# A change to a kernel

A Trainium2 kernel in Tile. Each change is traced through the code before it is run; then its result is given, and at the end why.

## The inputs

From the reference program:

~~~python
D_MODEL = 1024
BATCH = 1
SEQ = 1024
DEPTH = 1
D_CONV = D_MODEL
CONV_WIDTH = 3
HEAD_DIM = 64
HEADS_PER_GROUP = 8
DILATED_GROUPS = ((128, 1), (512, 4), (2048, 16))
N_ATTN_HEADS = HEADS_PER_GROUP * len(DILATED_GROUPS)
D_ATTN = N_ATTN_HEADS * HEAD_DIM
D_ATTN_OUT = HEADS_PER_GROUP * HEAD_DIM
BLOCK = 128
ROT_DIM = HEAD_DIM // 4
ROPE_THETA = 500000.0
PEER_HEADS = 8
PEER_N_KEYS = 128
PEER_N_EXPERTS = PEER_N_KEYS * PEER_N_KEYS
PEER_TOPK = 16
PEER_D_HALF = 128
PEER_D_QUERY = 2 * PEER_D_HALF
PEER_CHUNK = 128
RMS_EPS = 1e-6
kernel_name = "hybrid_gatedconv_dilatedattn_peer"
_drawn_inputs = setup_inputs
def setup_inputs(seed: int = 0) -> dict:
    key = jax.random.key(seed)
    ks = jax.random.split(key, 16)
    f32 = jnp.float32
    d_in = 3 * D_CONV + 3 * D_ATTN + 2 * D_MODEL
    x = jax.random.normal(ks[0], (BATCH, SEQ, D_MODEL), f32)
    offset = jax.random.randint(ks[1], (BATCH, 1), 0, 1024, dtype=jnp.int32)
    positions = (offset + jnp.arange(SEQ, dtype=jnp.int32)[None, :]).astype(jnp.int32)
    norm_mix = 1.0 + 0.01 * jax.random.normal(ks[2], (DEPTH, D_MODEL), f32)
    w_in = jax.random.normal(ks[3], (DEPTH, D_MODEL, d_in), f32) * D_MODEL ** -0.5
    conv_w = jax.random.normal(ks[4], (DEPTH, CONV_WIDTH, D_CONV), f32) * CONV_WIDTH ** -0.5
    w_conv_out = jax.random.normal(ks[5], (DEPTH, D_CONV, D_MODEL), f32) * D_CONV ** -0.5
    w_attn_out = jax.random.normal(ks[6], (DEPTH, D_ATTN_OUT, D_MODEL), f32) * D_ATTN_OUT ** -0.5
    gate_bias = 0.01 * jax.random.normal(ks[7], (DEPTH, 2, D_MODEL), f32)
    w_out = jax.random.normal(ks[8], (DEPTH, D_MODEL, D_MODEL), f32) * D_MODEL ** -0.5
    norm_ffn = 1.0 + 0.01 * jax.random.normal(ks[9], (DEPTH, D_MODEL), f32)
    peer_w_query = jax.random.normal(ks[10], (DEPTH, D_MODEL, PEER_HEADS * PEER_D_QUERY), f32) * D_MODEL ** -0.5
    peer_sub_keys = jax.random.normal(ks[11], (DEPTH, PEER_HEADS, 2, PEER_N_KEYS, PEER_D_HALF), f32) * PEER_D_HALF ** -0.5
    peer_down = jax.random.normal(ks[12], (DEPTH, PEER_N_EXPERTS, D_MODEL), f32) * D_MODEL ** -0.5
    peer_up = jax.random.normal(ks[13], (DEPTH, PEER_N_EXPERTS, D_MODEL), f32) * PEER_HEADS ** -0.5
    final_norm = 1.0 + 0.01 * jax.random.normal(ks[14], (D_MODEL,), f32)
    return {"x": x, "positions": positions, "norm_mix": norm_mix, "w_in": w_in,
            "conv_w": conv_w, "w_conv_out": w_conv_out, "w_attn_out": w_attn_out,
            "gate_bias": gate_bias, "w_out": w_out, "norm_ffn": norm_ffn,
            "peer_w_query": peer_w_query, "peer_sub_keys": peer_sub_keys,
            "peer_down": peer_down, "peer_up": peer_up, "final_norm": final_norm}
def setup_inputs(seed=0):
    import zlib
    import numpy as np
    out = dict(_drawn_inputs(seed))
    spreads = {}
    factors = {'norm_mix': 8.796,
     'gate_bias': 24.18,
     'norm_ffn': 200.0,
     'final_norm': 188.709,
     'w_attn_out': 4.257}
    for name, (base, spread) in spreads.items():
        noise = np.random.default_rng([zlib.crc32(name.encode()), seed]).standard_normal(out[name].shape)
        drawn = base * np.exp(spread * noise) if base else spread * noise
        out[name] = __import__('jax').numpy.asarray(drawn.astype(out[name].dtype))
    for name, factor in factors.items():
        out[name] = (out[name] * factor).astype(out[name].dtype)
    return out
~~~

## The kernel

This version passes the check below. Parts that the changes do not touch are left out, as marked.

~~~python
from contextlib import ExitStack
import concourse.bass as bass
import concourse.tile as tile
from concourse import mybir
from concourse.masks import make_identity
from concourse._compat import with_exitstack
F32 = mybir.dt.float32
F32R = mybir.dt.float32r
I32 = mybir.dt.int32
U32 = mybir.dt.uint32
AF = mybir.ActivationFunctionType
ALU = mybir.AluOpType
AX = mybir.AxisListType
PSUM = bass.MemoryType.PSUM
P = 128
T = 1024
TH = 512
D = 1024
KD = D // P
EPS = 1e-6
NEG = -1.0e30
LOW = -3.0e38
TWO_PI_1 = 6.28125
TWO_PI_2 = 1.935307179586476925286767e-3
MAGIC = 12582912.0
QUEUE = 'gpsimd'
BIGS = 10
ROWS = 4
TC = 32
NB = 4
PACE_B = 2.0
PACE_D = 2.0
PACE_C = 2.0
RATE_G = 0.75
STORED = 10
HOLD = 4
RAWS = 4
HILO = 2
LO_A = 1
LO_T = 3
LO_S = 0
LO_B = 0
SUBS = ((1, 2), (1, 1))
LO_D = 2
LO_C = 4
MODES = "pd"
OBUF = 4
GATES = 4
AFTER = 4
AT_P = 0
CHOOSE = (0, 1, 2, 3)
XT = (1,)
ORDER = (0, 1, 2, 3)
TILES = (4, 5, 6, 7, 1)
STB = 2
GXB = 2
AT3 = 0
UPS = 6
HELD = 6
PJ = 3
KVB = 1
FILL = ((0, 0, 0, 0), (1, 1, 1, 1), (1, 1, 1, 1))
@with_exitstack
def hybrid_layer(ctx, tc, x, xT, pos, rotc, norm_mix, w_proj, w_v, conv_w, w_conv_out, w_attn_out,
                 gate_bias, w_out, norm_ffn, w_query, sub_keys, down, down_t, up, final_norm, out):
    nc = tc.nc
    V, S, G, PE = nc.vector, nc.scalar, nc.gpsimd, nc.tensor
    SIDE = getattr(nc, QUEUE)
    const = ctx.enter_context(tc.tile_pool(name="const", bufs=1))
    m8 = ctx.enter_context(tc.tile_pool(name="m8", bufs=BIGS))
    wp = ctx.enter_context(tc.tile_pool(name="wp", bufs=2))
    gt = ctx.enter_context(tc.tile_pool(name="gt", bufs=ROWS))
    ex = ctx.enter_context(tc.tile_pool(name="ex", bufs=1))
    pj = ctx.enter_context(tc.tile_pool(name="pj", bufs=PJ, space=PSUM))
    psc = ctx.enter_context(tc.tile_pool(name="psc", bufs=2, space=PSUM))
    ppt = ctx.enter_context(tc.tile_pool(name="ppt", bufs=5 - PJ, space=PSUM))
    ppv = ctx.enter_context(tc.tile_pool(name="ppv", bufs=1, space=PSUM))
    dram = ctx.enter_context(tc.tile_pool(name="dram", bufs=1, space=bass.MemoryType.DRAM))
    mix = ExitStack()
    w2k = mix.enter_context(tc.tile_pool(name="w2k", bufs=2))
    sm = mix.enter_context(tc.tile_pool(name="sm", bufs=2))
    def big(name):
        return m8.tile([P, 4, TH], F32, tag="big", name=name)
    def bigr(name):
        return m8.tile([P, 4, TH], F32R, tag="big", name=name)
    ident = const.tile([P, P], F32, name="ident")
    make_identity(nc, ident)
    ones = const.tile([P, P], F32, name="ones")
    V.memset(ones, 1.0)
    diff = w2k.tile([P, P], F32, tag="t0", name="diff")
    G.iota(diff, pattern=[[1, P]], base=0, channel_multiplier=-1, allow_small_or_imprecise_dtypes=True)
    band = const.tile([P, 2, P], F32, name="band")
    V.tensor_scalar(band[:, 0], diff, 0.0, NEG, op0=ALU.is_lt, op1=ALU.mult)
    V.tensor_scalar(band[:, 1], diff, 0.0, NEG, op0=ALU.is_gt, op1=ALU.mult)
    di = w2k.tile([P, P], I32, tag="t1", name="di")
    G.iota(di, pattern=[[1, P]], base=P, channel_multiplier=-1)
    V.tensor_scalar(di, di, 3, None, op0=ALU.bitwise_and)
    V.tensor_copy(diff, di)
    comb = const.tile([P, 2, P], F32, name="comb")
    V.tensor_scalar(comb[:, 0], diff, 0.0, NEG, op0=ALU.not_equal, op1=ALU.mult)
    V.tensor_tensor(comb[:, 1], comb[:, 0], band[:, 1], op=ALU.min)
    io16 = const.tile([P, 16], F32, name="io16")
    G.iota(io16, pattern=[[1, 16]], base=0, channel_multiplier=0, allow_small_or_imprecise_dtypes=True)
    sel = const.tile([P, 4, P], F32, name="sel")
    G.iota(sel, pattern=[[-2, 4], [-1, 2], [0, 64]], base=0, channel_multiplier=1,
           allow_small_or_imprecise_dtypes=True)
    V.tensor_scalar(sel, sel, 0.0, None, op0=ALU.is_equal)
    rc = const.tile([P, 2], F32, name="rc")
    nc.sync.dma_start(rc, rotc)
    nmix = const.tile([P, KD], F32, name="nmix")
    nc.sync.dma_start(nmix, norm_mix)
    cw = const.tile([P, KD, 3], F32, name="cw")
    nc.sync.dma_start(cw, conv_w)
    gb = const.tile([P, 2, KD], F32, name="gb")
    nc.sync.dma_start(gb, gate_bias)
    halfpi = const.tile([P, 1], F32, name="halfpi")
    V.memset(halfpi, 1.5707963267948966)
    carry = const.tile([P, KD, 2], F32, name="carry")
    V.memset(carry, 0.0)
    iota = const.tile([P, P], F32, name="iota")
    G.iota(iota, pattern=[[1, P]], base=0, channel_multiplier=0, allow_small_or_imprecise_dtypes=True)
    qp = sm.tile([P, 4, 2, TH], F32, bufs=1, name="qp")
    for e in range(2):
        G.memset(qp[64 - 64 * e:128 - 64 * e, :, e], 0.0)
    u_d = dram.tile([P, KD, TH], F32, name="u_d")
    r_d = dram.tile([2, P, TH], F32, name="r_d")
    st_d = dram.tile([2, TH, 16], F32, name="st_d")
    k0_d = dram.tile([P, 4, P], F32, name="k0_d")
    v0_d = dram.tile([P, TH], F32, name="v0_d")
    kv_d = dram.tile([2, 2, P, 4, TH], F32, name="kv_d")
    h1_d = dram.tile([T, D], F32, name="h1_d")
    u2_d = dram.tile([T, D], F32, name="u2_d")
    y_d = dram.tile([2, KD, P, TH], F32, name="y_d")
    s_d = dram.tile([3, P, 16, P], F32, name="s_d")
    a_d = dram.tile([STORED, P, NB, TH], F32, name="a_d")
    g_d = dram.tile([(TH + len(XT) * P) // TC, P, P, TC], F32, name="g_d")
    def row_scale(src):
        g = wp.tile([P, D], F32, tag="raw", bufs=RAWS, name="grow")
        nc.sync.dma_start(g, src.to_broadcast([P, D]))
        return g
    wcount = [0]
    def weights(src, n=8, lo_dve=0):
        raw = wp.tile([P, n, D // n], F32, tag="raw", bufs=RAWS, name="raw")
        nc.sync.dma_start(raw, src)
        hi = wp.tile([P, n, D // n], F32R, tag="hi", bufs=HILO, name="hi")
        S.copy(hi, raw)
        lo = wp.tile([P, n, D // n], F32R, tag="lo", bufs=HILO, name="lo")
        wcount[0] += 1
        e = V if lo_dve and wcount[0] % lo_dve == 0 else G
        e.tensor_tensor(lo, raw, hi.bitcast(F32), op=ALU.subtract)
        return hi, lo
    def bank(b, name):
        if b < PJ:
            return pj.tile([P, TH], F32, tag="pj", name=name)
        return psc.tile([P, TH], F32, tag="sc", name=name)
    def mm3(ps, l, r, first, last):
        PE.matmul(ps, l[0], r[0], start=first, stop=False)
        PE.matmul(ps, l[0], r[1], start=False, stop=False)
        PE.matmul(ps, l[1], r[0], start=False, stop=last)
    def split(hi, lo, src, eng=None):
        S.copy(hi, src)
        (eng or V).tensor_tensor(lo, src, hi.bitcast(F32), op=ALU.subtract)
    def project(w, act, nk=KD, cols=slice(0, TH)):
        ps = pj.tile([P, TH], F32, tag="pj", name="ps")[:, 0:cols.stop - cols.start]
        for k in range(nk):
            mm3(ps, (w[0][:, k], w[1][:, k]), (act[0][k][:, cols], act[1][k][:, cols]), k == 0, k == nk - 1)
        return ps
    def wide(name, width, dt=F32):
        n = 4 * TH // width
        tiles = [m8.tile([P, n, width], dt, tag="big", name=f"{name}{a}") for a in range(KD // n)]
        return [t[:, a:] for t in tiles for a in range(n)]
    def row(t):
        return [a[:, 0] for a in t]
    def rstd_of(y, ss, t1):
        V.tensor_scalar(ss, ss, 1.0 / D, EPS, op0=ALU.mult, op1=ALU.add)
        S.sqrt(t1, ss)
        V.reciprocal(y, t1)
        V.tensor_tensor(t1, y, y, op=ALU.mult)
        V.tensor_tensor(t1, t1, ss, op=ALU.mult)
        V.tensor_scalar(t1, t1, -0.5, 1.5, op0=ALU.mult, op1=ALU.add)
        V.tensor_tensor(y, y, t1, op=ALU.mult)
    def tokrow(tiles, tt):
        return tiles[tt // 2].rearrange("p a b -> p (a b)")[:, (tt % 2) * D:(tt % 2) * D + D]
    result = {}
    picked = []
    done = []
    def natural(t, g):
        if g == 0:
            return t
        return t.rearrange("p (r i) -> p i r", r=4)
    def token_order(t, g):
        if g == 0:
            return t
        return t.rearrange("p (i r) -> p i r", r=4)
    def squares(pss, k, src):
        sq = w2k.tile([P, TH], F32, tag="t0", name="sq")
        S.activation(sq, src, AF.Square)
        PE.matmul(pss, ones, sq, start=(k == 0), stop=(k == KD - 1))
    def normed(hi, lo, k, src, rs, eng=None):
        u = w2k.tile([P, TH], F32, tag="t0", name="u")
        V.scalar_tensor_tensor(u, src, nmix[:, k:k + 1], rs, op0=ALU.mult, op1=ALU.mult)
        split(hi, lo, u, eng)
    def angles(Sn, Cn, tt, t0):
        pi = w2k.tile([P, TH], I32, tag="t1", name="pi")
        nc.sync.dma_start(pi, pos[:, t0:t0 + TH].to_broadcast([P, TH]))
        ang = w2k.tile([P, TH], F32, tag=tt, bufs=1 if tt == "t2" else 2, name="ang")
        V.tensor_copy(ang, pi)
        V.tensor_scalar(ang, ang, rc[:, 0:1], None, op0=ALU.mult)
        nn = w2k.tile([P, TH], F32, tag="t1", name="nn")
        V.tensor_scalar(nn, ang, 0.15915494309189535, MAGIC, op0=ALU.mult, op1=ALU.add)
        V.tensor_scalar(nn, nn, MAGIC, None, op0=ALU.subtract)
        V.scalar_tensor_tensor(ang, nn, -TWO_PI_1, ang, op0=ALU.mult, op1=ALU.add)
        V.scalar_tensor_tensor(ang, nn, -TWO_PI_2, ang, op0=ALU.mult, op1=ALU.add)
        V.tensor_scalar(ang, ang, 3.1415925, -3.1415925, op0=ALU.min, op1=ALU.max)
        S.activation(Sn, ang, AF.Sin)
        V.tensor_scalar(Sn, Sn, rc[:, 1:2], None, op0=ALU.mult)
        S.activation(ang, ang, AF.Abs)
        S.activation(Cn, ang, AF.Sin, bias=halfpi, scale=-1.0)
    def begin():
        xh = [big("xh0"), big("xh1")]
        for a in range(4):
            nc.sync.dma_start(xh[a // 2][:, 2 * (a % 2):2 * (a % 2) + 2], xT[:, 2 * a:2 * a + 2, 0:TH])
        pss = pj.tile([P, TH], F32, tag="pj", name="pss")
        for k in range(KD):
            squares(pss, k, xh[k // 4][:, k % 4])
        rs = w2k.tile([P, TH], F32, tag="Sn", bufs=1, name="rs")
        t1 = w2k.tile([P, TH], F32, tag="t1", name="t1")
        ss = w2k.tile([P, TH], F32, tag="t2", bufs=1, name="ss")
        V.tensor_copy(ss, pss)
        rstd_of(rs, ss, t1)
        uhi, ulo = row(wide("uhi", TH, F32R)), row(wide("ulo", TH, F32R))
        for k in range(KD):
            normed(uhi[k], ulo[k], k, xh[k // 4][:, k % 4], rs)
        Sn = w2k.tile([P, TH], F32, tag="Sn", bufs=1, name="Sn")
        Cn = w2k.tile([P, TH], F32, tag="Cn", bufs=1, name="Cn")
        angles(Sn, Cn, "t2", 0)
        result["in", 0] = ((uhi, ulo), rotary(Sn, Cn))
    def prepare():
        pss = pj.tile([P, TH], F32, tag="pj", name="pss")
        for c in range(4):
            raw = wp.tile([P, 2, TH], F32, tag="raw", bufs=RAWS, name="rawx")
            nc.sync.dma_start(raw, xT[:, 2 * c:2 * c + 2, TH:T])
            for k in range(2):
                squares(pss, 2 * c + k, raw[:, k])
            yield
        ss = w2k.tile([P, TH], F32, tag="x0", name="ss")
        V.tensor_copy(ss, pss)
        rs = w2k.tile([P, TH], F32, tag="x1", name="rs")
        t1 = w2k.tile([P, TH], F32, tag="t1", name="t1")
        rstd_of(rs, ss, t1)
        for c in range(4):
            raw = wp.tile([P, 2, TH], F32, tag="raw", bufs=RAWS, name="rawx")
            nc.sync.dma_start(raw, xT[:, 2 * c:2 * c + 2, TH:T])
            for k in range(2):
                V.scalar_tensor_tensor(raw[:, k], raw[:, k], nmix[:, 2 * c + k:2 * c + k + 1], rs,
                                       op0=ALU.mult, op1=ALU.mult)
            nc.sync.dma_start(u_d[:, 2 * c:2 * c + 2], raw)
            if c % 2:
                yield
        Sn = w2k.tile([P, TH], F32, tag="x0", name="Sn")
        Cn = w2k.tile([P, TH], F32, tag="x0", name="Cn")
        angles(Sn, Cn, "x1", TH)
        nc.sync.dma_start(r_d[0], Sn)
        nc.sync.dma_start(r_d[1], Cn)
    def prologue():
        uhi, ulo = wide("uhi", TH, F32R), wide("ulo", TH, F32R)
        for k in range(0, KD, 2):
            raw = wp.tile([P, 2, TH], F32, tag="raw", bufs=RAWS, name="rawx")
            nc.sync.dma_start(raw, u_d[:, k:k + 2])
            split(uhi[k][:, 0:2], ulo[k][:, 0:2], raw, G)
        Sn = w2k.tile([P, TH], F32, tag="Sn", bufs=1, name="Sn")
        Cn = w2k.tile([P, TH], F32, tag="Cn", bufs=1, name="Cn")
        nc.sync.dma_start(Sn, r_d[0])
        nc.sync.dma_start(Cn, r_d[1])
        result["in", 1] = ((row(uhi), row(ulo)), rotary(Sn, Cn))
    def rotary(Sn, Cn):
        swap = [8 * (k ^ 1) + j for k in range(4) for j in range(8)]
        def rotate(rows, g):
            raw = w2k.tile([P, TH], F32, tag="t0", name="rraw")
            for e in range(2):
                for hp in range(4):
                    nc.sync.dma_start(raw[64 * e + 16 * hp:64 * e + 16 * hp + 16], rows[e][:, hp])
            sw = w2k.tile([P, TH], F32, tag="t1", name="sw")
            V.stream_shuffle(sw, raw, swap)
            V.tensor_tensor(natural(raw, g), natural(raw, g), token_order(Cn, g), op=ALU.mult)
            V.tensor_tensor(natural(sw, g), natural(sw, g), token_order(Sn, g), op=ALU.mult)
            V.tensor_tensor(raw, raw, sw, op=ALU.add)
            for e in range(2):
                for hp in range(4):
                    nc.sync.dma_start(rows[e][:, hp], raw[64 * e + 16 * hp:64 * e + 16 * hp + 16])
        return rotate
    def mixer(half):
        t0 = half * TH
        U, rotate = result["in", half]
        uhi, ulo = U
        lo_dve = LO_B if half else LO_A
        fill = list(range(KD))
        def conv(c):
            pc = project(weights(w_proj[8 + c], lo_dve=lo_dve), U)
            cg = w2k.tile([P, TH], F32, tag="t0", name="cg")
            S.copy(cg, pc)
            px = project(weights(w_proj[16 + c], lo_dve=lo_dve), U)
            xc = w2k.tile([P, TH], F32, tag="t1", name="xc")
            S.copy(xc, px)
            z = w2k.tile([P, TH + 2], F32, tag="t2", bufs=1, name="z")
# ... lines 306 to 308 left out
            cv = w2k.tile([P, TH], F32, tag="t0", name="cv")
# ... lines 310 to 314 left out
            bg = w2k.tile([P, TH], F32, tag="t1", name="bg")
# ... lines 316 to 320 left out
        N = []
        st0 = sm.tile([P, 4, 2, 8], F32, tag="st0", bufs=1, name="st0")
        stats = sm.tile([P, 3, 4, 2, 8], F32, tag="stats", bufs=1, name="stats")
        for g in range(3):
# ... lines 325 to 344 left out
                        def tok(u):
                            a = u[k]
                            if g == 0:
                                return a[:, b * P:b * P + P]
                            return a.rearrange("p (i r) -> p r i", r=4)[:, b]
# ... lines 350 to 358 left out
            for hp in range(4):
                q_t = qp[:, hp]
                if half == 1:
                    kp = sm.tile([P, TH], F32, tag="kp", bufs=KVB, name="kp")
                    vp = sm.tile([P, 4, P], F32, tag="vp", bufs=KVB, name="vp")
# ... lines 364 to 370 left out
                pv = ppv.tile([P, 4, P], F32, tag="pv", name="pv")
                for b2, e in ((0, 0), (0, 1), (2, 0), (2, 1)):
# ... lines 373 to 383 left out
                    sc = psc.tile([P, 2, 2, P], F32, tag="sc", name="sc")
                    pm = w2k.tile([P, 2, 2, P], F32, tag="x0", name="pm")
                    mx = sm.tile([P, 2], F32, tag="mx", bufs=3, name="mx")
                    pt = ppt.tile([P, 2, 2, P], F32, tag="pt", name="pt")
                    pts = w2k.tile([P, 2, 2, P], F32, tag="x1", name="pts")
                    for j in range(2):
                        bs = slice((b2 + j) * P, (b2 + j) * P + P)
                        if prev[j]:
                            PE.matmul(sc[:, j, 0], q_t[:, e, bs], prev[j][0], start=True, stop=True)
                        PE.matmul(sc[:, j, 1], q_t[:, e, bs], k_t[:, hp, bs], start=True, stop=True)
                    for j in range(2):
                        o = 0 if prev[j] else 1
                        V.tensor_tensor_reduce(out=pm[:, j, o:], in0=sc[:, j, o:], in1=mask[:, o:], scale=1.0,
                                               scalar=LOW, op0=ALU.add, op1=ALU.max, accum_out=mx[:, j:j + 1])
                    V.tensor_scalar(nm[:, b2:b2 + 2, h], mx, -0.125, None, op0=ALU.mult)
                    for j in range(2):
# ... lines 400 to 403 left out
                        for c in range(o, 2):
                            PE.transpose(pt[:, j, c], pm[:, j, c], ident)
                        S.copy(pts[:, j, o:], pt[:, j, o:])
                        if prev[j]:
                            PE.matmul(pv[pr, b], prev[j][1], pts[:, j, 0], start=True, stop=False)
                        PE.matmul(pv[pr, b], v_t[:, b, vs], pts[:, j, 1], start=not prev[j], stop=True)
                yield 6.0 * (1 + half) / 2
                pvf = pv.rearrange("p b i -> p (b i)")
                if g == 0:
                    S.copy(n_t[:, hp], pvf)
                else:
                    S.copy(token_order(n_t[:, hp], g), natural(pvf, g))
                if half and CHOOSE[g]:
                    advance(CHOOSE[g], 9)
                if half == 0 and g == AT_P:
                    for _ in range(2):
                        next(second, None)
# ... lines 421 to 432 left out
                    nc.sync.dma_start(kv_d[g - 1, 1], v_t)
        for _ in second:
            pass
        aw = [w2k.tile([P, TH], F32, tag=t, bufs=1, name=f"aw_{t}") for t in ("Sn", "Cn", "t2")]
        for g in range(3):
            G.memset(aw[g], 0.0)
        low = sm.tile([P, 4, 8], F32, tag="low", bufs=1, name="low")
        wt = sm.tile([P, 3, 4, 8], F32, tag="wt", bufs=1, name="wt")
        lw = sm.tile([P, 3, 4, 8], F32, tag="lw", bufs=1, name="lw")
        nms, lls = stats[:, :, :, 0], stats[:, :, :, 1]
        each = low[:, None].to_broadcast([P, 3, 4, 8])
        V.tensor_tensor(low, nms[:, 0], nms[:, 1], op=ALU.min)
        V.tensor_tensor(low, low, nms[:, 2], op=ALU.min)
        V.tensor_tensor(wt, each, nms, op=ALU.subtract)
        S.activation(wt, wt, AF.Exp)
        V.tensor_tensor(lw, wt, lls, op=ALU.mult)
        V.tensor_tensor(low, lw[:, 0], lw[:, 1], op=ALU.add)
        V.tensor_tensor(low, low, lw[:, 2], op=ALU.add)
        V.reciprocal(low, low)
        V.tensor_tensor(wt, wt, each, op=ALU.mult)
        for g in range(3):
            ps = psc.tile([P, TH], F32, tag="sc", name="pst")
            for r in range(4):
                PE.transpose(ps[:8, r * P:r * P + P], wt[:, g, r], ident)
            S.copy(token_order(aw[g][:8], 1), natural(ps[:8], 1))
        ohi, olo = bigr("ohi"), bigr("olo")
        for hp in range(4):
            acc = w2k.tile([P, TH], F32, tag="t0", name="oacc")
            for g in range(3):
                pb = psc.tile([P, TH], F32, tag="sc", name="pb")
                PE.matmul(pb, sel[:, hp], aw[g], start=True, stop=True)
                if g == 0:
                    V.tensor_tensor(acc, N[g][:, hp], pb, op=ALU.mult)
                else:
                    tt = w2k.tile([P, TH], F32, tag="t1", name="ott")
                    V.tensor_tensor(tt, N[g][:, hp], pb, op=ALU.mult)
                    V.tensor_tensor(acc, acc, tt, op=ALU.add)
            split(ohi[:, hp], olo[:, hp], acc)
            yield 3.0
        while fill:
            yield from conv(fill.pop(0))
        O = ([ohi[:, hp] for hp in range(4)], [olo[:, hp] for hp in range(4)])
        def cuts(tiles, n):
            k = len(tiles) // n
            return [tiles[a:a + k] for a in range(0, len(tiles), k)]
        fronts = cuts(list(range(4)), SUBS[half][0])
        sgs = [[None, None] for _ in fronts]
        opened = [gates(half, U, tiles, sg) for tiles, sg in zip(fronts, sgs)]
        for n_f, tiles in enumerate(fronts):
            yield from opened[n_f]
            mm = {}
            yield from merge(half, O, tiles, sgs[n_f], mm)
            for some in cuts(tiles, SUBS[half][1]):
                after = iter(())
                if half == 0 and some[-1] == 3:
                    prologue()
                    after = result["next"] = mixer(1)
                elif n_f + 1 < len(fronts) and some[-1] == tiles[-1]:
                    after = opened[n_f + 1]
                yield from tail(half, some, mm, some[0] - tiles[0], after)
    def gates(half, U, tiles, sg):
        W = len(tiles) * P
        cols = slice(tiles[0] * P, tiles[0] * P + W)
        lo_dve = LO_B if half else LO_T if tiles[0] else LO_A
        for j in (1, 0):
            sg[j] = row(wide(f"sg{j}", W))
            for c in range(KD):
                pg = project(weights(w_proj[48 + 8 * j + c], lo_dve=lo_dve), U, cols=cols)
                S.activation(sg[j][c], pg, AF.Sigmoid, bias=gb[:, j, c:c + 1])
                yield 5.3
    def merge(half, O, tiles, sg, mm):
        nt = len(tiles)
        W = nt * P
        cols = slice(tiles[0] * P, tiles[0] * P + W)
        lo_dve = LO_B if half else LO_T if tiles[0] else LO_A
        for c in range(KD):
            raw = wp.tile([P, 4, P], F32, tag="raw", bufs=RAWS, name="rawa")
            nc.sync.dma_start(raw, w_attn_out[c])
            hi = wp.tile([P, 4, P], F32R, tag="hi", bufs=HILO, name="hia")
            lo = wp.tile([P, 4, P], F32R, tag="lo", bufs=HILO, name="loa")
            split(hi, lo, raw, G)
            pa = project((hi, lo), O, 4, cols=cols)
            ya = w2k.tile([P, TH], F32, tag="x1", name="ya")[:, 0:W]
# ... lines 516 to 520 left out
        for c in range(0, KD, ny):
            yf = wp.tile([P, ny, W], F32, tag="raw", bufs=RAWS, name="yf")
            nc.sync.dma_start(yf, y_d[half, c:c + ny, :, cols].rearrange("c p t -> p c t"))
            split(yhi[c][:, 0:ny], ylo[c][:, 0:ny], yf)
        Y = (row(yhi), row(ylo))
        mg = sg[0]
        for c in range(KD):
            py = project(weights(w_conv_out[c], lo_dve=lo_dve), Y, cols=slice(0, W))
            ys = w2k.tile([P, TH], F32, tag="x0", name="ys")[:, 0:W]
# ... lines 530 to 538 left out
    def tail(half, tiles, mm, off, after):
        t0 = half * TH
        nt = len(tiles)
        W = nt * P
        lo_dve = LO_B if half else LO_T if tiles[0] else LO_S
        mhi, mlo = mm[0], mm[1]
        def tokens(name):
            t = [big(f"{name}{a}") for a in range(nt // 2)]
            return [t[a // 2].rearrange("p a b -> p (a b)")[:, (a % 2) * D:(a % 2) * D + D] for a in range(nt)]
        h1 = tokens("h1")
# ... lines 549 to 568 left out
        for a in range(nt):
            st = sm.tile([P, 3], F32, tag="st", name="st")
# ... lines 571 to 578 left out
        for k in range(KD):
            ps = pj.tile([P, TH], F32, tag="pj", name="pst2")[:, 0:W]
# ... lines 581 to 587 left out
        s_t = [m8.tile([P, 16, P], F32, tag="big", name=f"s_t{t}") for t in kept]
        first = choose(lambda hc: s_t[0][:, hc], False, picked, V) if half == 0 and kept else iter(())
        for hc in range(16):
            if hc % 4 == 0:
                sk = w2k.tile([P, 4, P], F32, tag="x0", name="sk")
                nc.sync.dma_start(sk, sub_keys[hc // 4])
            pq = project(weights(w_query[hc], lo_dve=lo_dve), U2, cols=slice(0, W))
            qt = w2k.tile([P, TH], F32, tag="x1", name="qt")[:, 0:W]
            S.copy(qt, pq)
            pk = psc.tile([P, 4, P], F32, tag="sc", name="pk")
# ... lines 598 to 601 left out
            if sent:
                others = w2k.tile([P, 3, P], F32, tag="t0", name="others")[:, 0:len(sent)]
# ... lines 604 to 612 left out
    def choose(column, last, picks, eng=G):
        tv = ex.tile([P, 16, 16], F32, tag="tv", name="tv")
        ti = ex.tile([P, 16, 16], U32, tag="ti", name="ti")
# ... lines 616 to 625 left out
        tif = ex.tile([P, 2, 8, 16], F32, tag="tif", name="tif")
        V.tensor_copy(tif, ti.rearrange("p (h c) k -> p c h k", c=2))
        e12 = ex.tile([P, 3, 8, 16], F32, tag="e12", bufs=2, name="e12")
        best = e12[:, 2]
        bp = ex.tile([P, 8, 16], U32, tag="bp", name="bp")
        cand = ex.tile([P, 8, 64], F32, tag="wk", bufs=1, name="cand")
# ... lines 632 to 642 left out
        dec = ex.tile([P, 4, 8, 16], F32, tag="wk", bufs=1, name="dec")
# ... lines 644 to 646 left out
        paf = ex.tile([P, 2, 8, 16], F32, tag="paf", name="paf")
# ... lines 648 to 651 left out
        V.scalar_tensor_tensor(ra, pp, 48.0, ra, op0=ALU.subtract, op1=ALU.max)
        V.tensor_scalar(m, ra, 2.0, None, op0=ALU.mult)
        V.scalar_tensor_tensor(m, ra, 1.0, m, op0=ALU.add, op1=ALU.min)
        V.tensor_scalar(m, m, 2.0, None, op0=ALU.mult)
        V.scalar_tensor_tensor(m, ra, 6.0, m, op0=ALU.add, op1=ALU.min)
        V.tensor_scalar(m, m, 4.0, None, op0=ALU.mult)
        V.scalar_tensor_tensor(m, ra, 48.0, m, op0=ALU.add, op1=ALU.min)
        V.tensor_tensor(rb, pp, m, op=ALU.subtract)
# ... lines 660 to 663 left out
        other = ex.tile([P, 16, 16], F32, tag="wk", bufs=1, name="other")
        for k in range(16):
            into = (found, other)[k % 2]
            wk = ex.tile([P, 16, 16], F32, tag="wq", bufs=2, name="wq") if k > 1 else into
# ... lines 668 to 673 left out
        eng.tensor_tensor(found, found, other, op=ALU.add)
        gs = ex.tile([P, 8], F32, tag="gs", name="gs")
        ge = ex.tile([P, 8, 16], F32, tag="ge", bufs=GATES + 2, name="ge")
# ... lines 677 to 681 left out
        if not last:
            V.scalar_tensor_tensor(e12[:, 2], e12[:, 0], 128.0, e12[:, 1], op0=ALU.mult, op1=ALU.add)
            idx = ex.tile([P, P], I32, tag="idx", bufs=GATES, name="idx")
# ... lines 685 to 688 left out
    def stored(tt):
        part = {}
        def column(hc):
            if hc % 2 == 0:
                part[0] = ex.tile([P, 2, P], F32, tag="sv", bufs=2, name="sv")
                SIDE.dma_start(part[0], s_d[tt - 1, :, hc:hc + 2])
            return part[0][:, hc % 2]
        return column
    later = [None] + [choose(stored(tt), False, picked) for tt in (1, 2, 3)]
    def advance(tt, n):
        for _ in range(n):
            next(later[tt], None)
    def finish(acc, r, junk, st, nfin, queue):
        S.activation(junk, acc, AF.Square, accum_out=st[:, 0:1])
        rstd_of(st[:, 1:2], st[:, 0:1], st[:, 2:3])
        V.scalar_tensor_tensor(acc, acc, st[:, 1:2], nfin, op0=ALU.mult, op1=ALU.mult)
        queue.dma_start(out[r], acc)
    xready = {}
    def experts():
        for tt in ORDER:
# ... lines 709 to 713 left out
            ut = ex.tile([P, D], F32, tag="ut", name="ut")
            SIDE.dma_start(ut, u2_d[r])
            a = ex.tile([P, P], F32, tag="a", name="a")
            for e in range(P):
                row = gt.tile([P, D], F32, tag="row", name="row")
# ... lines 719 to 724 left out
            if tt in XT:
                ax = ex.tile([P, P], F32, tag=f"ax{tt}", name="ax")
# ... lines 727 to 730 left out
            acc = ex.tile([P, D], F32, tag="acc", name="acc")
            SIDE.dma_start(acc, h1_d[r])
            for e in range(P):
                row = gt.tile([P, D], F32, tag="row", name="rowu")
# ... lines 735 to 738 left out
            st = ex.tile([P, 3], F32, tag="st", name="st")
            nfin = gt.tile([P, D], F32, tag="row", name="nfin")
            SIDE.dma_start(nfin, final_norm.to_broadcast([P, D]))
            finish(acc, r, ut, st, nfin, SIDE)
    def dense():
# ... lines 744 to 746 left out
        den = bld.enter_context(tc.tile_pool(name="den", bufs=2))
        NG = P // NB
        NT = 4 + len(XT)
        gas = {}
        def hidden(q):
            ga = big("ga")
            for ii in range(NB):
                ps = project(weights(down_t[NB * q + ii], lo_dve=LO_D if q >= STORED else LO_C), U2)
                S.activation(ga[:, ii], ps, AF.Gelu)
                yield 5.3
            if q < STORED:
                nc.sync.dma_start(a_d[q], ga)
            else:
                gas[q] = ga
        def fetch(q):
            ga = gas[q] = big("ga")
            nc.sync.dma_start(ga, a_d[q])
        def chosen(tt):
            if tt == AT3:
                yield from later[ORDER[3]]
            got = []
            yield from choose(lambda hc: s_t[tt][:, hc], True, got)
            yield from build(got[0], tt * P // TC)
        def given(k):
            while XT[k] not in xready:
                next(result["side"])
            idx, ax = xready[XT[k]]
            part = den.tile([P, 2, P], U32, tag="part", bufs=1, name="part")
            V.tensor_scalar(part[:, 0], idx.bitcast(U32), 7, None, op0=ALU.logical_shift_right)
            V.tensor_scalar(part[:, 1], idx.bitcast(U32), 127, None, op0=ALU.bitwise_and)
            name = den.tile([P, 2, P], F32, tag="name", bufs=1, name="name")
            V.tensor_copy(name, part)
            yield from build((name[:, 0], name[:, 1], ax), (TH + k * P) // TC)
        def routes():
            for k in range(len(XT)):
                yield from given(k)
            for tt in range(4):
                yield from chosen(tt)
        def build(srcs, c0):
                sT = den.tile([P, 4, P], F32, tag="sT", bufs=STB, name="sT")
                for j, src in enumerate(srcs):
                    ps = psc.tile([P, P], F32, tag="sc", name="ps_t")
# ... lines 789 to 791 left out
                for c in range(c0, c0 + P // TC):
                    stg = [den.tile([P, 32, TC], F32, tag="stg", bufs=UPS, name="stg") for _ in range(4)]
                    for t4 in range(TC // 4):
                        ps = psc.tile([P, 4, P], F32, tag="sc", name="psg")
                        k0 = (c * TC + t4 * 4) % P
                        i1, i2, gv, ng = (sT[:, j, k0:k0 + 4] for j in range(4))
                        oa = den.tile([P, 4, P], F32, tag="oa", bufs=OBUF, name="oa")
                        ob = den.tile([P, 4, P], F32, tag="ob", bufs=OBUF, name="ob")
# ... lines 800 to 826 left out
        def weigh(q):
            gg = m8.tile([P, TH // TC, NB, TC], F32, tag="big", name="gg")
# ... lines 829 to 836 left out
            for k in range(len(XT)):
                gx = up_p.tile([P, P // TC, NB, TC], F32, tag="gx", bufs=GXB, name="gx")
                c0 = (TH + k * P) // TC
                nc.sync.dma_start(gx, g_d[c0:c0 + P // TC, :, NB * q:NB * q + NB].rearrange("c j i t -> j c i t"))
                xh = up_p.tile([P, NB, P], F32R, tag="xh", name="xh")
                xl = up_p.tile([P, NB, P], F32R, tag="xl", name="xl")
                view = [t.rearrange("p i (c t) -> p c i t", t=TC) for t in (xh, xl)]
                S.copy(view[0], gx)
                V.tensor_tensor(view[1], gx, view[0].bitcast(F32), op=ALU.subtract)
                parts.append((xh, xl))
            return parts
        ready = {}
        builder = routes()
        debt = 0.0
        first = list(range(STORED, STORED + HOLD))
        order = list(first)
        for k in range(NG):
            order += [q for q in (k,) if q < STORED] + [q for q in (STORED + HOLD + k,) if q < NG]
        for q in list(range(STORED)) + first:
            for c in hidden(q):
                yield c / PACE_C
# ... lines 858 to 864 left out
        up_p = ctx.enter_context(tc.tile_pool(name="up_p", bufs=2))
        keep = [(psc, "sc")] * 2 + [(ppt, "pt")] * (5 - PJ) + [(ppv, "pv")] + [(pj, "pj")] * (PJ - 2)
        places = [(n, tt) for n in (1, 0) for tt in range(NT)]
        held = {at: p.tile([P, TH], F32, tag=t, name=f"held{at[0]}{at[1]}") for at, (p, t) in zip(places, keep)}
        rest_t = up_p.tile([P, 2 * NT - len(keep), TH], F32, tag="rest", bufs=1, name="rest")
        rest = {at: rest_t[:, k] for k, at in enumerate(places[len(keep):])}
        rounds = {}
        for n in range(2):
            stay, move = ([tt for tt in range(NT) if ((n, tt) in held) == want] for want in (True, False))
            rounds[n] = [stay + move[:2]] + [move[k:k + 2] for k in range(2, len(move), 2)]
        h1 = []
        ready[order[0]] = weigh(order[0])
        for n_q, q in enumerate(order):
            start, end = n_q == 0, n_q == NG - 1
            if n_q + 1 < NG and order[n_q + 1] not in gas:
                nxt = order[n_q + 1]
                if nxt < STORED:
                    fetch(nxt)
                else:
                    for c in hidden(nxt):
                        yield c / PACE_D
            if end:
                h1 += [big(f"h1b{k}") for k in range((NT + 1) // 2)]
                for k, tt in enumerate(TILES):
                    nc.sync.dma_start(tokrow(h1, k), h1_d[tt * P:tt * P + P])
            if not end:
                ready[order[n_q + 1]] = weigh(order[n_q + 1])
            parts = ready.pop(q)
            for n in range(2):
                uu = []
                for ii in range(0, NB, 2):
                    raw = wp.tile([P, 2, TH], F32, tag="raw", bufs=RAWS, name="rawu")
                    r0 = (NB * q + ii) * P
                    nc.sync.dma_start(raw, up[r0:r0 + 2 * P, n * TH:n * TH + TH].rearrange("(a p) d -> p a d", a=2))
                    uh = up_p.tile([P, 2, TH], F32R, tag="uu", bufs=UPS, name="uh")
                    ul = up_p.tile([P, 2, TH], F32R, tag="uu", bufs=UPS, name="ul")
                    split(uh, ul, raw, G)
                    uu.append((uh, ul))
                for some in rounds[n]:
                    acc = {tt: held[n, tt] if (n, tt) in held else pj.tile([P, TH], F32, tag="pj", name="psu")
                           for tt in some}
                    for ii in range(0, NB, 2):
                        uh, ul = uu[ii // 2]
                        for tt in some:
                            new, done = (start, end) if (n, tt) in held else (True, True)
                            for j in range(2):
                                mm3(acc[tt], (parts[tt][0][:, ii + j], parts[tt][1][:, ii + j]), (uh[:, j], ul[:, j]),
                                    new and ii + j == 0, done and ii + j == NB - 1)
                            yield 1.3 / PACE_D
                    for tt in some:
                        ps = acc[tt]
                        if (n, tt) in rest:
                            d = rest[n, tt]
                            if start:
                                S.copy(d, ps)
                            else:
                                V.tensor_tensor(d, d, ps, op=ALU.add)
                            ps = d
                        if end:
                            d = tokrow(h1, tt)[:, n * TH:n * TH + TH]
                            V.tensor_tensor(d, d, ps, op=ALU.add)
        nfin = wp.tile([P, D], F32, tag="raw", bufs=RAWS, name="nfin")
        nc.sync.dma_start(nfin, final_norm.to_broadcast([P, D]))
        for k, tt in enumerate(TILES):
            st = up_p.tile([P, 3], F32, tag="st", name="st")
            junk = up_p.tile([P, D], F32, tag="uu", bufs=UPS, name="junk")
            finish(tokrow(h1, k), slice(tt * P, tt * P + P), junk, st, nfin, nc.sync)
    begin()
    for _ in mixer(0):
        pass
    side = result["side"] = experts()
    due = 0.0
    def main():
        for c in result["next"]:
            yield c / PACE_B
        yield from dense()
# ... lines 941 to 950 left out
def kernel(**inputs):
# ... lines 952 to 958 left out
    def chunks(w, k):
        return w.reshape(k, P, -1, P).transpose(2, 1, 0, 3)
    def moving(w):
        return w.reshape(4, 2, P, -1, TH).transpose(3, 0, 2, 1, 4)
    inv = np.array([1.0, 500000.0 ** -0.125, 500000.0 ** -0.25, 500000.0 ** -0.375, 500000.0 ** -0.5,
                    500000.0 ** -0.625, 500000.0 ** -0.75, 500000.0 ** -0.875], np.float32)
    rotc = np.zeros((P, 2), np.float32)
    rotc[:, 0] = np.tile(inv, P // 8)
    rotc[:, 1] = np.tile(np.repeat(np.array([-1.0, 1.0], np.float32), 8), P // 16)
    arrays = {
        "x": x,
        "xT": x.reshape(T, KD, P).transpose(2, 1, 0),
        "pos": i["positions"],
        "rotc": rotc,
        "norm_mix": i["norm_mix"].reshape(KD, P).T,
        "w_proj": chunks(proj, KD),
        "w_v": moving(w_in[:, 6144:7680]),
        "conv_w": i["conv_w"][0].reshape(3, KD, P).transpose(2, 1, 0),
        "w_conv_out": chunks(i["w_conv_out"][0], KD),
        "w_attn_out": chunks(i["w_attn_out"][0], 4),
        "gate_bias": i["gate_bias"][0].reshape(2, KD, P).transpose(2, 0, 1),
        "w_out": moving(i["w_out"][0]),
        "norm_ffn": i["norm_ffn"].reshape(1, D),
        "w_query": chunks(i["peer_w_query"][0], KD),
        "sub_keys": i["peer_sub_keys"][0].reshape(4, 4, P, P).transpose(0, 3, 1, 2),
        "down": i["peer_down"][0],
        "down_t": i["peer_down"][0].reshape(P, P, KD, P).transpose(0, 3, 2, 1),
        "up": i["peer_up"][0],
        "final_norm": i["final_norm"].reshape(1, D),
# ... lines 988 to 990 left out
    args = [nc.dram_tensor(n, a.shape, mybir.dt.from_np(a.dtype), kind="ExternalInput").ap()
            for n, a in arrays.items()]
    out = nc.dram_tensor("out_0", (T, D), F32, kind="ExternalOutput").ap()
# ... lines 994 to 998 left out
~~~

## The check

Each version is built for the chip and then run in the instruction-level simulator with its race detector on. The run must end, and the outputs must be finite and agree with the reference within bounds. A version can fail by a data race, a semaphore race, a deadlock, NaN or inf, wrong values, a read of memory that it has not written, or a refusal by the build. The simulator fills memory that was never written with NaN and refuses most reads of bytes that still belong to an earlier tile. Tile gives a tile its slot at its first write; tiles of one tag take their slots in the order in which the code first writes them, while other ready work may be reordered; a deadlock over slots is found when the kernel is built.

## Change 1, to the kernel above

~~~diff
--- before.py
+++ after.py
@@ -32,7 +32,7 @@
 PACE_D = 2.0
 PACE_C = 2.0
 RATE_G = 0.75
-STORED = 10
+STORED = 22
 HOLD = 4
 RAWS = 4
 HILO = 2
@@ -83,6 +83,9 @@
         return m8.tile([P, 4, TH], F32, tag="big", name=name)
     def bigr(name):
         return m8.tile([P, 4, TH], F32R, tag="big", name=name)
+    xh = [big("xh0"), big("xh1")]
+    for a in range(KD):
+        nc.sync.dma_start(xh[a // 4][:, a % 4], xT[:, a, 0:TH])
     ident = const.tile([P, P], F32, name="ident")
     make_identity(nc, ident)
     ones = const.tile([P, P], F32, name="ones")
@@ -101,10 +104,13 @@
     V.tensor_tensor(comb[:, 1], comb[:, 0], band[:, 1], op=ALU.min)
     io16 = const.tile([P, 16], F32, name="io16")
     G.iota(io16, pattern=[[1, 16]], base=0, channel_multiplier=0, allow_small_or_imprecise_dtypes=True)
-    sel = const.tile([P, 4, P], F32, name="sel")
-    G.iota(sel, pattern=[[-2, 4], [-1, 2], [0, 64]], base=0, channel_multiplier=1,
+    sel = const.tile([P, 4, P], F32R, name="sel")
+    which = w2k.tile([P, 4, P], F32, tag="x0", name="which")
+    G.iota(which, pattern=[[-2, 4], [-1, 2], [0, 64]], base=0, channel_multiplier=1,
            allow_small_or_imprecise_dtypes=True)
-    V.tensor_scalar(sel, sel, 0.0, None, op0=ALU.is_equal)
+    below = w2k.tile([P, 4, P], F32, tag="x1", name="below")
+    V.tensor_scalar(below, which, 32.0, None, op0=ALU.is_equal)
+    V.scalar_tensor_tensor(sel, which, 0.0, below, op0=ALU.is_equal, op1=ALU.add)
     rc = const.tile([P, 2], F32, name="rc")
     nc.sync.dma_start(rc, rotc)
     nmix = const.tile([P, KD], F32, name="nmix")
@@ -192,10 +198,17 @@
         if g == 0:
             return t
         return t.rearrange("p (i r) -> p i r", r=4)
-    def squares(pss, k, src):
+    def squares(tot, k, src, eng):
+        if k == 0:
+            S.activation(tot, src, AF.Square)
+            return
         sq = w2k.tile([P, TH], F32, tag="t0", name="sq")
         S.activation(sq, src, AF.Square)
-        PE.matmul(pss, ones, sq, start=(k == 0), stop=(k == KD - 1))
+        eng.tensor_tensor(tot, tot, sq, op=ALU.add)
+    def spread(tot):
+        pss = pj.tile([P, TH], F32, tag="pj", name="pss")
+        PE.matmul(pss, ones, tot, start=True, stop=True)
+        return pss
     def normed(hi, lo, k, src, rs, eng=None):
         u = w2k.tile([P, TH], F32, tag="t0", name="u")
         V.scalar_tensor_tensor(u, src, nmix[:, k:k + 1], rs, op0=ALU.mult, op1=ALU.mult)
@@ -217,12 +230,10 @@
         S.activation(ang, ang, AF.Abs)
         S.activation(Cn, ang, AF.Sin, bias=halfpi, scale=-1.0)
     def begin():
-        xh = [big("xh0"), big("xh1")]
-        for a in range(4):
-            nc.sync.dma_start(xh[a // 2][:, 2 * (a % 2):2 * (a % 2) + 2], xT[:, 2 * a:2 * a + 2, 0:TH])
-        pss = pj.tile([P, TH], F32, tag="pj", name="pss")
+        tot = w2k.tile([P, TH], F32, tag="Cn", bufs=1, name="tot")
         for k in range(KD):
-            squares(pss, k, xh[k // 4][:, k % 4])
+            squares(tot, k, xh[k // 4][:, k % 4], V)
+        pss = spread(tot)
         rs = w2k.tile([P, TH], F32, tag="Sn", bufs=1, name="rs")
         t1 = w2k.tile([P, TH], F32, tag="t1", name="t1")
         ss = w2k.tile([P, TH], F32, tag="t2", bufs=1, name="ss")
@@ -236,13 +247,14 @@
         angles(Sn, Cn, "t2", 0)
         result["in", 0] = ((uhi, ulo), rotary(Sn, Cn))
     def prepare():
-        pss = pj.tile([P, TH], F32, tag="pj", name="pss")
+        tot = w2k.tile([P, TH], F32, tag="x1", name="tot")
         for c in range(4):
             raw = wp.tile([P, 2, TH], F32, tag="raw", bufs=RAWS, name="rawx")
             nc.sync.dma_start(raw, xT[:, 2 * c:2 * c + 2, TH:T])
             for k in range(2):
-                squares(pss, 2 * c + k, raw[:, k])
+                squares(tot, 2 * c + k, raw[:, k], G)
             yield
+        pss = spread(tot)
         ss = w2k.tile([P, TH], F32, tag="x0", name="ss")
         V.tensor_copy(ss, pss)
         rs = w2k.tile([P, TH], F32, tag="x1", name="rs")
@@ -433,7 +445,7 @@
                     nc.sync.dma_start(kv_d[g - 1, 1], v_t)
         for _ in second:
             pass
-        aw = [w2k.tile([P, TH], F32, tag=t, bufs=1, name=f"aw_{t}") for t in ("Sn", "Cn", "t2")]
+        aw = [w2k.tile([P, TH], F32R, tag=t, bufs=1, name=f"aw_{t}") for t in ("Sn", "Cn", "t2")]
         for g in range(3):
             G.memset(aw[g], 0.0)
         low = sm.tile([P, 4, 8], F32, tag="low", bufs=1, name="low")
@@ -454,7 +466,9 @@
             ps = psc.tile([P, TH], F32, tag="sc", name="pst")
             for r in range(4):
                 PE.transpose(ps[:8, r * P:r * P + P], wt[:, g, r], ident)
-            S.copy(token_order(aw[g][:8], 1), natural(ps[:8], 1))
+            high = token_order(aw[g][:8], 1)
+            S.copy(high, natural(ps[:8], 1))
+            V.tensor_tensor(token_order(aw[g][32:40], 1), natural(ps[:8], 1), high.bitcast(F32), op=ALU.subtract)
         ohi, olo = bigr("ohi"), bigr("olo")
         for hp in range(4):
             acc = w2k.tile([P, TH], F32, tag="t0", name="oacc")
@@ -885,6 +899,9 @@
                         yield c / PACE_D
             if end:
                 h1 += [big(f"h1b{k}") for k in range((NT + 1) // 2)]
+                nfin = m8.tile([P, 2, D], F32, tag="big", name="nfin")
+                nc.sync.dma_start(nfin[:, 0], final_norm.to_broadcast([P, D]))
+                nfin, junk = nfin[:, 0], nfin[:, 1]
                 for k, tt in enumerate(TILES):
                     nc.sync.dma_start(tokrow(h1, k), h1_d[tt * P:tt * P + P])
             if not end:
@@ -900,7 +917,7 @@
                     ul = up_p.tile([P, 2, TH], F32R, tag="uu", bufs=UPS, name="ul")
                     split(uh, ul, raw, G)
                     uu.append((uh, ul))
-                for some in rounds[n]:
+                for some in [[tt] for tt in range(NT)] if end and n else rounds[n]:
                     acc = {tt: held[n, tt] if (n, tt) in held else pj.tile([P, TH], F32, tag="pj", name="psu")
                            for tt in some}
                     for ii in range(0, NB, 2):
@@ -923,12 +940,10 @@
                         if end:
                             d = tokrow(h1, tt)[:, n * TH:n * TH + TH]
                             V.tensor_tensor(d, d, ps, op=ALU.add)
-        nfin = wp.tile([P, D], F32, tag="raw", bufs=RAWS, name="nfin")
-        nc.sync.dma_start(nfin, final_norm.to_broadcast([P, D]))
-        for k, tt in enumerate(TILES):
-            st = up_p.tile([P, 3], F32, tag="st", name="st")
-            junk = up_p.tile([P, D], F32, tag="uu", bufs=UPS, name="junk")
-            finish(tokrow(h1, k), slice(tt * P, tt * P + P), junk, st, nfin, nc.sync)
+                        if end and n:
+                            st = up_p.tile([P, 3], F32, tag="st", name="st")
+                            r0 = TILES[tt] * P
+                            finish(tokrow(h1, tt), slice(r0, r0 + P), junk, st, nfin, nc.sync)
     begin()
     for _ in mixer(0):
         pass
~~~

### Trace

1. Hunks in order.
 - `STORED` goes 10 to 22: it sets the first dimension of `a_d`, the branches in `hidden`, `first`, `order`, and the choice between `LO_D` and `LO_C`.
 - `xh0`/`xh1` (tag `big`, pool `m8`) are made at the top, with eight loads of one `[P, TH]` slice each.
 - `sel` becomes F32R and is built from `which` (`x0`) and `below` (`x1`).
 - `squares` sums in SBUF, and `spread` does one matmul into `pj`.
 - `begin` uses `tot` in tag `Cn`; `prepare` uses `tot` in tag `x1`, with adds on GpSimd.
 - `aw` becomes F32R, and its low part goes to partitions 32:40.
 - `nfin` and `junk` move to one `big` slot. The last pass over n=1 runs one tile at a time, with `finish` inside it.

2. `STORED = 22`. `first` = 22..25. For k=0 the order adds 0 and 26, for k=5 it adds 5 and 31, and for k=6..21 only k. The length is 4 + 22 + 6 = 32 = `NG`, each q once. `hidden` runs before the loop for 0..21 and 22..25; 26..31 run inside it. Is any q weighed without its activations? At n_q=3 `nxt` is 0, below `STORED`, so `fetch(0)` reads the written `a_d[0]`. At n_q=4 `nxt` is 26 and `hidden(26)` sets `gas[26]`. At n_q=30 `nxt` is 21 and is fetched. `a_d` holds indices 0..21 at 1 MiB each. Every q is covered.

3. Slots of `big` (10) under the new order. `gas` holds four tiles before the first `weigh`, as with 10..13 before. The alternation fetch, hidden, fetch, hidden is the same. The old tail was a run of `hidden` with `U2` alive; the new tail is a run of fetches after the last `U2` read, so pressure falls. The builder stepping (858 to 864) and part of `weigh` are left out. More stored tiles come before `first`, and each stored `ga` is released after its DMA, so the printed lines give no new simultaneous holder.

4. `xh`. The two tiles are [P,4,512] F32 and take two of the ten slots, as they did in `begin`. Loop trips: a=0 writes `xh[0][:,0]`, a=3 `xh[0][:,3]`, a=4 `xh[1][:,0]`, a=7 `xh[1][:,3]`. `begin` reads `xh[k // 4][:, k % 4]` by closure. Does another binding shadow it? The `xh` in `weigh` is local to `weigh`. All eight slices are written before their reads, and Tile orders DMA against reader.

5. `sel`. The iota gives `which` = p - 2hp - e, with e the column half. `below` is 1 where that equals 32. The fused op gives (which==0) + below, so row 2hp+e and row 2hp+e+32 hold 1. For hp=3, e=1 these are rows 7 and 39. Both operands of the Vector op are SBUF tiles starting at partition 0, and the values 0 and 1 survive F32R rounding. `which` and `below` are 2 KiB in existing tags of that size. This part is consistent.

6. `squares` in `begin`. k=0 writes `tot` by activation, so nothing unwritten is read; k=1..7 add `sq` on Vector. The `ones` matmul then sums 128 partitions: the same total as eight accumulated matmuls. `tot` holds the single `Cn` slot until that matmul; the later `Cn` tile is first written in `angles`, after `rs`, which itself needs `pss`. No cycle. `rs` and the later `Sn` share their tag as before.

7. `prepare` holds `tot` in `x1` (2 slots) over four yields, while attention writes `pts` in `x1`. Can this deadlock? `tot` keeps one slot and successive `pts` tiles share the other; each `pts` is last read by the `pv` matmuls of its own trip, which need nothing from `tot`. Slots come from a free pool, so a long-lived tile does not block the other slot. `spread` releases `tot` before `rs` needs a slot, and afterwards `rs` is the only long holder, over the yields at c=1 and c=3. Two long holders never coexist: `ang`, also in `x1`, is written after the last yield, within one run of `angles`. This closes on the slot count.

8. GpSimd adds in `prepare`. `eng.tensor_tensor(tot, tot, sq)` has SBUF operands only. Each core works on its own 16 partitions, and read and write sit on the same partitions. The two `t0` slots for `sq` return after each add. PSUM is no longer held across yields; `spread` takes one `pj` tile for one F32 matmul of 512 columns, one bank.

9. `aw`. `G.memset(aw[g], 0.0)` covers all 128 partitions, so the matmul meets no NaN in rows 8..31 or 40..127. Is a memset into F32R accepted? The dtype is 4 bytes wide and 0.0 needs no rounding; the Trainium skill does not say that it is refused. This stays the least certain operand. `S.copy(high, ...)` writes rounded values to rows 0..7. The subtraction takes `ps[:8]` in PSUM and `high` in SBUF, both from partition 0, and writes rows 32..39: one PSUM input, one SBUF input, and an output at a quadrant start. Input and output views are all [8,128,4]; `natural` on `ps` reads r*128+i and `token_order` writes i*4+r, the same pairing for both halves.

10. Values of `pb`. Both matmul operands are now F32R, so no mixed pair arises. Row 2hp+e gives the high part and row 2hp+e+32 the rest, each times 1, so `pb` = high + low, near fp32. ScalarE and Vector both read the `pst` bank. PSUM forbids two engines in one bank and quadrant at once, and Tile serializes same-bank pairs within a tensor; the Vector op also depends on `high`. No collision follows.

11. `nfin` and `junk`. [P,2,D] F32 is 8192 bytes, exactly one `big` slot. At `end`, `NT`=5 gives three `h1b` tiles, plus one here, plus the current parts. `U2` is past its last reader, and every `ga` has been weighed. Even with two F32R tiles for the current parts and two for the previous ones, 3+1+2+2 = 8, at most 10. Older tiles end by work that does not wait on these. `nfin[:,0]` is filled by DMA; `junk` is written by the Square before anyone reads it.

12. The last round. `keep` has 2+2+1+1 = 6 entries, so (1,0)..(1,4) and (0,0) are held. For n=1 the old round is all five tiles at once; the new one is [0],[1],..,[4]. In each, ii=0 and 2 and j=0,1 run in the same order into that tile's own bank; `done and ii + j == NB - 1` is true only at ii+j=3. Does reuse of `uu` starve? n=1 needs four of six slots and all five tiles read them; `junk` left that tag, so nothing else claims it.

13. Early `finish`. It needs both halves of `tokrow(h1, tt)`: n=0 was added in the preceding pass (rounds [0,1,2] and [3,4]), n=1 immediately before. For tt=0 the rows are 512..639, for tt=4 rows 128..255, matching `TILES` and the `h1_d` loads. The Square writes all D columns of `junk`, and the next trip waits by WAW tracking. Tiles 2 and 3 share one `h1b` tile but disjoint columns, so they do not mix.

14. Removed waits: the old final loop ran after everything; now its reads depend on `d`, which Tile tracks. No semaphore is written by hand. SBUF growth: none in `up_p`, `wp` or `m8`; `sel` keeps its size.

15. Weighing. No step produced a certain fault. The riskiest access is the F32R `aw`, with its memset and its write at partitions 32:40, closed by the full-tile `G.memset` and by `sel` selecting both rows. Second is `tot` held in `x1`, closed by the slot count of step 7. Left-out builder stepping keeps some doubt about slots. The forecast is that the version passes.

Verdict before the run: it passes the check (chance of passing: 77 in 100).

### Result

The version was refused by the build.

~~~text
AssertionError: memset: ap has dtype dt.float32r, which MEMSET cannot write (the compiler back end fails NEFF generation with NCC_IXCG864, an ISA check); memset a float32 bitcast of the access pattern instead, ap.bitcast(dt.float32), which fills it with the constant's float32 bits (a float32r matmul truncates the low 12 mantissa bits of whatever the tile holds)
  line 1010, in kernel: hybrid_layer(tc, *args, out)
  line 948, in hybrid_layer: for _ in mixer(0):
  line 450, in mixer: G.memset(aw[g], 0.0)
~~~

## Trying a fix

Step 9 met this operand and left it as least certain, arguing that four bytes and a 0.0 make the write legal. The message refuses it: MEMSET cannot write float32r, whatever the value, and `aw` became F32R in this change. The repair can fill the same bytes through a float32 view, `aw[g].bitcast(F32)`, and keep the tile F32R.

~~~diff
--- before.py
+++ after.py
@@ -448,5 +448,5 @@
         aw = [w2k.tile([P, TH], F32R, tag=t, bufs=1, name=f"aw_{t}") for t in ("Sn", "Cn", "t2")]
         for g in range(3):
-            G.memset(aw[g], 0.0)
+            G.memset(aw[g].bitcast(F32), 0.0)
         low = sm.tile([P, 4, 8], F32, tag="low", bufs=1, name="low")
         wt = sm.tile([P, 3, 4, 8], F32, tag="wt", bufs=1, name="wt")
~~~

The bitcast covers all 128 partitions and 512 columns of each `aw` tile, so MEMSET sees float32 and rows 8..31 and 40..127 still hold zero for the `sel` matmul. No slot or byte count changes. The build stopped at line 450, so everything after `mixer(0)` reached that point is untested: the reordered stores, the `big` tile for `nfin` and the left-out stepping could hide a slot deadlock. The odds stay favourable. Chance of passing: 77 in 100.

The patched version passed the check.

The run confirms that the float32 view removes the refusal and that nothing behind it in the build or the simulation fails; the patched version was not run on a chip. The patch cures the fault: the same bytes are zeroed, `aw` stays F32R, and no order or part of the change is given up. The other printed memsets target F32 tiles, so no second place needs mending. Hunks that no run tested alone are not proven.

## Why change 1 failed

The rule that decides the case comes from the build's own assertion: what counts is the dtype of the access pattern that MEMSET writes, not the constant or the element's width. The fill is a line that the change left alone. Before the change the `aw` tiles were F32, and that dtype protected it.

On a chip. The build refuses this version, so no program exists and nothing reaches a chip.

The trace in hindsight. Step 9 went wrong. It asked whether a memset into F32R is accepted and rested on "The dtype is 4 bytes wide and 0.0 needs no rounding" and on the absence of a known refusal. Neither shows that the instruction may write that dtype. Step 15 then named the same access the riskiest and closed it with the fill covering the tile, which answers the NaN question and not the legality one.

The printed code gave a hint: before the change every printed F32R tile is written by a copy, an arithmetic op or `split`, and each printed memset targets an F32 tile. The pairing of instruction and dtype was new in the printed code, and it deserved far more doubt than a forecast of 77.

Step 7 has a slip that changes nothing: it holds `rs` over the yields at c=1 and c=3, but the last read of `rs` is in the c=3 trip before its yield, so in code order `rs` is held over the yield at c=1 alone.

To carry over. When a tile's dtype is changed to float32r for a matmul, check each instruction that writes the tile, unchanged fills included: a memset cannot write a float32r access pattern, but it can fill the tile through a float32 bitcast.
